# A change to a kernel

A Trainium2 kernel in raw Bass. Each change is traced through the code before it is run; then its result is given, and at the end why.

## The inputs

From the reference program:

~~~python
D_MODEL = 1024
BATCH = 1
SEQ = 256
DEPTH = 1
D_CONV = D_MODEL
CONV_WIDTH = 31
N_HEADS = 8
HEAD_DIM = 64
V_DIM = 2 * HEAD_DIM
ROT_DIM = HEAD_DIM // 4
ROPE_THETA = 500000.0
Q_BLOCK = 128
QK_W = N_HEADS * 2 * HEAD_DIM
V_W = N_HEADS * V_DIM
N_EXPERTS = 32
TOP_K = 4
D_FF = D_MODEL
SWIGLU_ALPHA = 1.702
SWIGLU_LIMIT = 7.0
EPS = 1e-6
IN_COLS = 2 * D_CONV + 2 * QK_W + V_W + 2 * D_MODEL
kernel_name = 'hybrid_conformer_diffattn_moe_block'
_drawn_inputs = setup_inputs
def setup_inputs(seed: int = 0) -> dict:
    key = jax.random.key(seed)
    ks = jax.random.split(key, 32)
    f32 = jnp.float32
    L = DEPTH
    def nrm(k, shape, scale):
        return jax.random.normal(k, shape, f32) * scale
    return {
        'x': nrm(ks[0], (BATCH, SEQ, D_MODEL), 1.0),
        'c': nrm(ks[1], (BATCH, D_MODEL), 1.0),
        'positions': (jnp.arange(SEQ, dtype=jnp.int32)[None, :]
                      + jax.random.randint(ks[2], (BATCH, 1), 0, 1024, dtype=jnp.int32)),
        'w_ada': nrm(ks[3], (L, D_MODEL, 6 * D_MODEL), 0.5 * D_MODEL ** -0.5),
        'b_ada': nrm(ks[4], (L, 6 * D_MODEL), 0.02),
        'norm1_g': 1.0 + nrm(ks[5], (L, D_MODEL), 0.1),
        'w_in': nrm(ks[6], (L, D_MODEL, IN_COLS), D_MODEL ** -0.5),
        'conv_w': nrm(ks[7], (L, CONV_WIDTH, D_CONV), CONV_WIDTH ** -0.5),
        'conv_b': nrm(ks[8], (L, D_CONV), 0.02),
        'conv_ln_g': 1.0 + nrm(ks[9], (L, D_CONV), 0.1),
        'conv_ln_b': nrm(ks[10], (L, D_CONV), 0.02),
        'w_conv_out': nrm(ks[11], (L, D_CONV, D_MODEL), D_CONV ** -0.5),
        'b_conv_out': nrm(ks[12], (L, D_MODEL), 0.02),
        'q_norm_g': 1.0 + nrm(ks[13], (L, HEAD_DIM), 0.1),
        'k_norm_g': 1.0 + nrm(ks[14], (L, HEAD_DIM), 0.1),
        'lambda_q1': nrm(ks[15], (L, HEAD_DIM), 0.1),
        'lambda_k1': nrm(ks[16], (L, HEAD_DIM), 0.1),
        'lambda_q2': nrm(ks[17], (L, HEAD_DIM), 0.1),
        'lambda_k2': nrm(ks[18], (L, HEAD_DIM), 0.1),
        'subln_g': 1.0 + nrm(ks[19], (L, V_DIM), 0.1),
        'w_attn_out': nrm(ks[20], (L, V_W, D_MODEL), V_W ** -0.5),
        'b_gate': nrm(ks[21], (L, 2 * D_MODEL), 0.02),
        'w_o': nrm(ks[22], (L, D_MODEL, D_MODEL), D_MODEL ** -0.5),
        'norm2_g': 1.0 + nrm(ks[23], (L, D_MODEL), 0.1),
        'w_router': nrm(ks[24], (L, D_MODEL, N_EXPERTS), D_MODEL ** -0.5),
        'b_router': nrm(ks[25], (L, N_EXPERTS), 0.01),
        'w_up': nrm(ks[26], (L, N_EXPERTS, D_MODEL, 2 * D_FF), D_MODEL ** -0.5),
        'b_up': nrm(ks[27], (L, N_EXPERTS, 2 * D_FF), 0.02),
        'w_down': nrm(ks[28], (L, N_EXPERTS, D_FF, D_MODEL), D_FF ** -0.5),
        'b_down': nrm(ks[29], (L, N_EXPERTS, D_MODEL), 0.02),
    }
def setup_inputs(seed=0):
    import zlib
    import numpy as np
    out = dict(_drawn_inputs(seed))
    spreads = {}
    factors = {'conv_b': 6.231,
     'conv_ln_g': 3.539,
     'conv_ln_b': 8.0,
     'b_conv_out': 6.887,
     'q_norm_g': 4.637,
     'k_norm_g': 5.349,
     'lambda_q1': 6.327,
     'lambda_k1': 8.0,
     'lambda_q2': 6.476,
     'lambda_k2': 8.0,
     'subln_g': 2.964,
     'b_gate': 8.0,
     'b_router': 4.571,
     'b_up': 8.0,
     'b_down': 8.0}
    for name, (base, spread) in spreads.items():
        noise = np.random.default_rng([zlib.crc32(name.encode()), seed]).standard_normal(out[name].shape)
        drawn = base * np.exp(spread * noise) if base else spread * noise
        out[name] = __import__('jax').numpy.asarray(drawn.astype(out[name].dtype))
    for name, factor in factors.items():
        out[name] = (out[name] * factor).astype(out[name].dtype)
    return out
~~~

## The kernel

This version passes the check below. Parts that the changes do not touch are left out, as marked.

~~~python
import math
from contextlib import ExitStack
import concourse.bass as bass
from concourse import mybir
F32 = mybir.dt.float32
BF16 = mybir.dt.bfloat16
I32 = mybir.dt.int32
U32 = mybir.dt.uint32
ALU = mybir.AluOpType
ACT = mybir.ActivationFunctionType
AX = mybir.AxisListType.X
P = 128
T = 256
TT = T // P
D = 1024
KD = D // P
NB = 512
HEADS = 8
HD = 64
VD = 128
ROT = 16
HALF = ROT // 2
THETA = 500000.0
TAPS = 31
PAD = TAPS - 1
EXPERTS = 32
# ... lines 27 to 32 stand in the diff
PARTS = 5
MEAN_AT, VAR_AT = 2, 4
ALPHA = 1.702
LIMIT = 7.0
LAM_INIT = 0.2
SUBLN = 1.0 - LAM_INIT
BLOCKF = KD * NB
RING = 6
NSLOT = 11
# ... lines 42 to 51 left out
def build(nc, x, c, positions, w_ada, b_ada, norm1_g, w_in, conv_w, conv_b, conv_ln_g, conv_ln_b,
# ... lines 53 to 55 left out
    with ctx:
        def sb(name, shape, dt=F32):
            return ctx.enter_context(nc.sbuf_tensor(name, shape, dt))
        def sem(name):
            return ctx.enter_context(nc.semaphore(name))
# ... lines 61 to 65 left out
        u_conv = sb("u_conv", [P, KD, PAD + T])
        late = sb("late", [P, 3 * D // 2])
        ident = sb("ident", [P, P])
        unit_ends = sb("unit_ends", [1, EXPERTS], I32)
# ... lines 70 to 98 left out
        ada_bias = early[:, 0:3 * NB].rearrange("p (g n) -> p g n", g=3)
        convw_rows = early[:, 4 * NB:4 * NB + 2 * P].rearrange("p (a c) -> p a c", a=2)
        norm2_rows = early[0:4, 5 * NB:5 * NB + T]
        col_rows = early[0:64, 6 * NB:6 * NB + P]
        lam_in = early[:, 3200:3456].rearrange("p (i e) -> p i e", i=4)
        qk_g = early[:, 3456:3584].rearrange("p (i e) -> p i e", i=2)
        rot = early[:, 3584:3840].rearrange("p (i g j) -> p i g j", i=4, g=8)
        rope = early[:, 3840:3968].rearrange("p (i t j) -> p i t j", i=8, t=TT)
        qk_sq = early[:, 4 * NB:5 * NB]
        x1T = buf_d
        area_q = buf_d[:, :, :].rearrange("p a b -> p (a b)")
# ... lines 110 to 124 stand in the diff
        lgT_sb = area_k[:, 64:64 + T]
# ... lines 126 to 136 stand in the diff
        gate2 = area_k[:, 1616:1616 + NB]
        xg_scale, xg_shift = (area_k[:, 2128 + KD * i:2128 + KD * i + KD].rearrange("p (g r) -> p r g", r=2) for i in range(2))
        rstd2 = area_k[:, 2144:2144 + TT]
        ebias = late[0:3 * EXPERTS, :].bitcast(BF16)
        ebias_f, ebias_r = (slot(HEAD_SLOT, D * i, D * i + D)[0:3 * EXPERTS, :] for i in range(2))
        modrow2 = late[:, 0:2 * NB].rearrange("p (a n) -> p a n", a=2)
# ... lines 143 to 157 left out
        thr = small([EXPERTS, T // SLOTS])
        above = small([EXPERTS, T // SLOTS])
# ... lines 160 to 189 left out
        iota_e = small([P, UCOLS])
        iota_s = small([P, GROUPS, SLOTS])
# ... lines 192 to 194 left out
        PS = [ctx.enter_context(nc.psum_tensor(f"bank{i}", [P, NB], F32)) for i in range(8)]
        UP, GX, DOWN, TR = PS[0], PS[1], PS[2], PS[3]
        Y = [[PS[4], PS[5]], [PS[6], PS[7]]]
        blk_full = [sem(f"blk_full{i}") for i in range(RING)]
        w_full = [sem(f"w_full{i}") for i in range(NSLOT)]
        chunk_used = [sem(f"chunk{j}_used") for j in range(CHUNKS)]
        in_c, in_x, in_rows, in_cols, in_small, in_bias, in_moe, in_eb, in_rows2 = (
            sem(n) for n in ("in_c", "in_x", "in_rows", "in_cols", "in_small", "in_bias", "in_moe",
                             "in_eb", "in_rows2"))
        made = sem("constants_made")
        zeroed = sem("bias_rows_zeroed")
        c_ready, ada_done, xT_done = (sem(n) for n in ("c_ready", "ada_done", "xT_done"))
        place_ready, ends_ready, warm = sem("place_ready"), sem("ends_ready"), sem("sqrt_table_warm")
        conv_in = [sem(f"conv_rows{i}_in") for i in range(4)]
        row_done, row_kept, col_done, mod1_ready, vec_done, quarter_done, lo_full, lo_free = (
            sem(n) for n in ("row_done", "row_kept", "col_done", "mod1_ready", "vec_done", "quarter_done",
                             "lo_full", "lo_free"))
        xn_ready, h1T_low, h1T_high = (sem(n) for n in ("xn_ready", "h1T_low", "h1T_high"))
        bank_full = [sem(f"bank_full{i}") for i in range(4)]
        bank_free = [sem(f"bank_free{i}") for i in range(4)]
        glu_sig, qk_ready, rope_ready, rope_arg = (sem(n) for n in ("glu_sig", "qk_ready", "rope_ready", "rope_arg"))
        act_step, dve_step, x_ssq = sem("act_step"), sem("dve_step"), sem("x_ssq")
        sc_full, s_max, exp_done, pa_ready, o_ready = (
            sem(n) for n in ("sc_full", "s_max", "exp_done", "pa_ready", "o_ready"))
        on_ready, lam_arg = (
            sem(n) for n in ("on_ready", "lam_arg"))
        conv_done, csq_ready, ln_ready, sw_sig, swish_ready = (
            sem(n) for n in ("conv_done", "csq_ready", "ln_ready", "sw_sig", "swish_ready"))
        gate_ready, mixed, h_sq, h_rms, ws_ready, b2_done, pos0_ready = (
            sem(n) for n in ("gate_ready", "mixed", "h_sq", "h_rms", "ws_ready", "b2_done", "pos0_ready"))
        lg_ready, tw_ready, routed_ready, comb_ready, m_ready, oh_ready, units_ready = (
# ... lines 226 to 233 stand in the diff
        out_left, out_right, stored, u_step = sem("out_left"), sem("out_right"), sem("stored"), sem("u_step")
        def block_of(w, col):
            return w[0, :, col:col + NB].rearrange("(k p) n -> p k n", p=P)
        def ada_block(col, i):
            return w_ada[0, :, col:col + 4 * NB].rearrange("(p k) n -> p k n", k=KD)[:, 2 * i:2 * i + 2, :]
        FIRST_ADA, FIRST_CONV = (0, 2, 3, 5), (1, 4)
# ... lines 240 to 244 left out
        blocks += [ada_block(4 * NB, i) for i in range(4)]
        QK0 = len(blocks)
        blocks += [block_of(w_in, NB * i) for i in range(4, 8)]
        ADA0[1] = len(blocks)
        blocks += [ada_block(8 * NB, i) for i in range(4)]
        V0 = len(blocks)
        blocks += [block_of(w_in, NB * i) for i in range(8, 10)]
        GATE0 = len(blocks)
        blocks += [block_of(w_in, NB * i) for i in range(10, 14)]
        COUT0 = len(blocks)
        blocks += [block_of(w_conv_out, 0), block_of(w_conv_out, NB)]
        AOUT0 = len(blocks)
        blocks += [block_of(w_attn_out, 0), block_of(w_attn_out, NB)]
        WO0 = len(blocks)
        blocks += [block_of(w_o, 0), block_of(w_o, NB)]
# ... lines 260 to 275 left out
        def chunk_slot(e, j):
            return (CHUNKS * e + j) % NSLOT
        def chunk_landed(e, j):
            return 16 * ((CHUNKS * e + j) // NSLOT + 1)
        def wslot(e, j):
            return slot(SLOT_ORDER[chunk_slot(e, j)])
        def up_chunk(e, g):
            return wslot(e, g).rearrange("p (r n) -> p r n", r=2)
        def down_chunk(e, h):
            return wslot(e, 4 + h).rearrange("p (g r n) -> p g r n", g=2, r=2)
        def up_group(flat, g):
            return flat.rearrange("p (h c b q) -> p h b c q", h=2, b=2, q=4)[:, g // 2, g % 2, :, :]
# ... lines 288 to 310 left out
        OT_USE = use_of["oT", 0]
# ... lines 312 to 317 left out
        units_bank, units_full = PS[END_USE % 4], sem("units_full")
# ... lines 319 to 346 left out
        def conv_bank(k):
            return PS[4 + k] if k < 4 else bank(CONV_USE + k)
        def full(eng, use):
            eng.wait_ge(bank_full[use % 4], use // 4 + 1)
        def freed(eng, use):
            eng.wait_ge(bank_free[use % 4], use // 4 + 1)
# ... lines 353 to 358 stand in the diff
            sp.dma_start(cT[:], c.rearrange("b (p k) -> p (b k)", k=KD)).then_inc(in_c, 16)
            sp.dma_start(x_tok[:], x[0].rearrange("(t p) d -> p t d", p=P)).then_inc(in_x, 16)
            for i in range(4):
                for m in range(2):
                    n, dst, src = first_ada(i, m)
                    sp.dma_start(dst, src).then_inc(blk_full[place(n)], 16)
                for h in range(2):
                    src = w_in[0, T * i:T * i + T, D * h:D * h + NB].rearrange("(k p) n -> p k n", p=P)
                    sp.dma_start(first_conv(i)[:, :, h, :], src).then_inc(conv_in[i], 16)
                if i == 0:
                    sp.wait_ge(zeroed, 1)
                    for m in range(2):
                        rows = b_ada[0, D * m:D * m + D].rearrange("(i j c) -> j i c", i=4, j=2)
                        dst = ada_bias[64 * m:64 * m + 64:32, 0, :].rearrange("j (i c) -> j i c", i=4)
                        sp.dma_start(dst, rows).then_inc(in_rows, 16)
            for n, src in enumerate(blocks):
# ... lines 375 to 377 left out
                dst = blk(n, src.shape[1])
                for half in range(parts_of(n)):
                    pair = parts_of(n) == 2
                    sp.dma_start(dst[:, :, T * half:T * half + T] if pair else dst,
                                 src[:, :, half, :] if pair else src).then_inc(blk_full[place(n)], 16)
            def load_chunk(e, j):
                if j < 4:
                    src = w_up[0, e, 2 * P * j:2 * P * j + 2 * P, :].rearrange("(p r) n -> p (r n)", r=2)
                    dst = wslot(e, j)
                else:
                    src = w_down[0, e, NB * (j - 4):NB * (j - 4) + NB, :].rearrange("(p r) n -> p (r n)", r=4)
                    dst = wslot(e, j)
                sp.dma_start(dst, src).then_inc(w_full[chunk_slot(e, j)], 16)
# ... lines 391 to 411 left out
            for e in range(EXPERTS - 1):
                end = sp.value_load(unit_ends[0:1, e:e + 1], min_val=e + 1, max_val=UCOLS - 1)
                for j in range(CHUNKS):
                    n = CHUNKS * e + j + NSLOT
                    if n < CHUNKS * EXPERTS:
                        sp.wait_ge(chunk_used[j], end)
                        load_chunk(n // CHUNKS, n % CHUNKS)
            for tt in range(TT):
                sp.wait_ge(out_left, tt + 1)
                sp.dma_start(out[0, tt * P:(tt + 1) * P, 0:NB], x_tok[:, tt, 0:NB]).then_inc(stored, 16)
            sp.wait_ge(stored, 16 * 2 * TT)
        @block.gpsimd
        def _(pool):
            g = nc.gpsimd
            n = 0
            def step(ins):
                nonlocal n
                n += 1
                ins.then_inc(made, 1)
                pool.wait_ge(made, n)
# ... lines 432 to 450 left out
            step(g.iota(thr[:], pattern=[[SLOTS, T // SLOTS]], base=0, channel_multiplier=0,
# ... lines 452 to 457 left out
            step(g.iota(iota_e[:], pattern=[[1, UCOLS]], base=0, channel_multiplier=0,
                        allow_small_or_imprecise_dtypes=True))
            step(g.iota(iota_s[:], pattern=[[0, GROUPS], [1, SLOTS]], base=0, channel_multiplier=0,
# ... lines 461 to 467 left out
            def parts(dst, src, rest, sem_, n):
                part(g.tensor_copy(dst[0:96, :], src[0:96, :]), sem_, n + 1)
                part(g.tensor_tensor(rest[0:96, :], src[0:96, :], dst[0:96, :], ALU.subtract), sem_, n + 2)
                for q in (1, 2):
                    rows = slice(32 * q, 32 * q + 32)
                    part(g.tensor_copy(dst[rows, :], rest[rows, :]), sem_, n + 2 + q)
                part(g.tensor_tensor(dst[64:96, :], rest[64:96, :], dst[64:96, :], ALU.subtract), sem_, n + PARTS)
# ... lines 475 to 477 left out
            for piece in range(3):
                src = b_up[0, :, D * piece:D * piece + D] if piece < 2 else b_down[0]
                dst = ebias[:, D * piece:D * piece + D]
                for q in range(3):
                    pool.dma_start(ebias_f[32 * q:32 * q + 32, :], src).then_inc(in_eb, 16)
                if piece == 0:
                    pool.wait_ge(swish_ready, KD)
                    for i in range(2):
                        for q in range(4):
                            pool.dma_start(gate1[32 * q:32 * q + 32, NB * i:NB * i + NB],
# ... lines 488 to 490 left out
                                           modrow2[64 + 32 * i:96 + 32 * i, 1, :]).then_inc(mod_ready, 16)
                    pool.wait_ge(mod_ready, 16 * 12)
                pool.wait_ge(in_eb, 48 * (piece + 1))
                parts(dst, ebias_f, ebias_r, ebias_ready, PARTS * piece)
            pool.wait_ge(h_sq, 4)
            g.tensor_copy(place_s, iota_s).then_inc(place_ready, 1)
# ... lines 497 to 502 stand in the diff
            s = nc.scalar
            def load(dst, src, into):
                act_e.dma_start(dst, src).then_inc(into, 16)
            act_e.wait_ge(in_c, 16)
            s.activation(c_sig[:], cT[:], ACT.Sigmoid).then_inc(act_step, 1)
# ... lines 508 to 523 left out
            s.activation(rstd[:, 0:TT], ssq[:, 0:TT], ACT.Sqrt, scale=1.0 / D, bias=eps[:]).then_inc(x_ssq, 1)
            for i in range(4):
                act_e.wait_ge(xT_done, 1 + 2 * (i // 2))
                act_e.wait_ge(mod1_ready, i + 1)
                s.activation(h1T[:, 2 * i, :], PS[2][:, T * (i % 2):T * (i % 2) + T], ACT.Identity,
                             scale=mod1[:, 1, 2 * i:2 * i + 1], bias=mod1[:, 0, 2 * i:2 * i + 1]).then_inc(h1T_low, 1)
            for i, w in enumerate((lambda_q1, lambda_k1, lambda_q2, lambda_k2)):
                load(lam_in[:, i, :], w.to_broadcast([P, HD]), in_small)
            for i, w in enumerate((q_norm_g, k_norm_g)):
                load(qk_g[:, i, :], w.to_broadcast([P, HD]), in_small)
            for tt in range(TT):
                load(pos_i[:, tt:tt + 1], positions[0, tt * P:(tt + 1) * P].rearrange("(p o) -> p o", o=1), in_small)
            def glu_gate(k):
# ... lines 537 to 541 left out
                s.activation(sg_conv[:, k % 4, :], conv_bank(k)[:, T:2 * T], ACT.Sigmoid).then_inc(glu_sig, 1)
            for k in range(5):
                glu_gate(k)
            load(br_b[:], b_router.to_broadcast([P, EXPERTS]), in_bias)
# ... lines 546 to 558 left out
            for i in range(8):
# ... lines 560 to 564 left out
                s.activation(qk_ss[:, 1, :], qk_ss[:, 0, :], ACT.Sqrt, scale=1.0 / HD, bias=eps[:]).then_inc(glu_sig, 1)
            for i in range(4):
                full(act_e, V_USE[i])
                s.copy(v_tok[:, i % 2, NB * (i // 2):NB * (i // 2) + NB], bank(V_USE[i])[:, :]).then_inc(
                    bank_free[V_USE[i] % 4], 1)
            for i in range(8):
                full(act_e, QKT_USE + i)
                dst = (qT if i < 4 else kT)[:, 2 * (i % 4):2 * (i % 4) + 2, :]
                s.copy(dst, bank(QKT_USE + i)[:, :].rearrange("p (h t) -> p h t", h=2)).then_inc(
                    bank_free[(QKT_USE + i) % 4], 1)
            def keep_aT(h):
                use = aT_use(h)
                full(act_e, use)
                s.copy(aT[:], bank(use)[:, 0:384]).then_inc(bank_free[use % 4], 1)
# ... lines 579 to 584 left out
            for h in range(HEADS):
                par = h % 2
                act_e.wait_ge(s_max, h + 1)
                for part in range(2):
                    sc = PS[4 + 2 * par + part]
                    for blk_q, (a, b) in enumerate(((0, P), (P, 3 * P))):
                        at = 2 * blk_q + part
                        s.activation(pr[:, par, part, a:b], sc[:, a:b], ACT.Exp, scale=HD ** -0.5,
                                     bias=smax[:, par, at:at + 1], accum_out=ssum[:, par, at:at + 1]).then_inc(exp_done, 1)
# ... lines 594 to 605 left out
                if h == VAR_AT:
                    full(act_e, VAR_USE)
                    s.activation(ln_std[:], bank(VAR_USE)[:, 0:T], ACT.Sqrt, scale=1.0 / D, bias=eps[:]).then_inc(
                        bank_free[VAR_USE % 4], 1)
                if h == VAR_AT + 1:
                    act_e.wait_ge(ln_ready, 1)
                    for k in range(KD):
                        s.activation(u_conv[:, k, 0:T], conv_acc[:, k, :], ACT.Sigmoid, scale=cols[:, 8 + k:9 + k],
# ... lines 614 to 617 left out
            s.activation(rstd[:], ssq[:], ACT.Sqrt, scale=1.0 / VD, bias=eps[:]).then_inc(o_ready, 1)
            for i in range(2):
                s.activation(gates[:, KD * i:KD * i + KD, :], gates[:, KD * i:KD * i + KD, :], ACT.Sigmoid).then_inc(gate_ready, 1)
            for i in range(4):
                full(act_e, OT_USE + i)
                s.activation(oT[:, 4 * (i % 2):4 * (i % 2) + 4, P * (i // 2):P * (i // 2) + P],
                             bank(OT_USE + i)[:, :].rearrange("p (k t) -> p k t", k=4), ACT.Copy,
                             scale=cols[:, 25:26]).then_inc(bank_free[(OT_USE + i) % 4], 1)
            def square(tt, half):
                freed(act_e, WO_USE + 2 * tt + half)
                if tt or half:
                    act_e.wait_ge(h_sq, 2 * tt + half)
                s.activation(junk, x_tok[:, tt, NB * half:NB * half + NB], ACT.Square,
                             accum_out=h_ss[:, half, tt:tt + 1]).then_inc(h_sq, 1)
            def keep_x1T(i):
                tt, half = i // 2, i % 2
                full(act_e, X1T_USE[i])
                s.copy(x1T[:, 4 * half:4 * half + 4, P * tt:P * tt + P],
# ... lines 636 to 644 left out
            for tt in range(TT):
                s.activation(rstd2[:, tt:tt + 1], h_ss[:, 1, tt:tt + 1], ACT.Sqrt, scale=1.0 / D,
                             bias=h_bias[:, tt:tt + 1]).then_inc(h_rms, 1)
            full(act_e, LGT_USE)
            s.copy(lgT_sb, bank(LGT_USE)[:, 0:T]).then_inc(bank_free[LGT_USE % 4], 1)
            act_e.wait_ge(lg_ready, 1)
            for tt in range(TT):
                s.activation(tw[:, TOPK * tt:TOPK * tt + TOPK], top[:, tt, 0:TOPK], ACT.Exp, bias=top_neg[:, tt:tt + 1],
                             accum_out=tsum[:, tt:tt + 1]).then_inc(tw_ready, 1)
                s.activation(ex[:, tt, :], lg[:, tt, :], ACT.Exp, bias=top_neg[:, tt:tt + 1]).then_inc(tw_ready, 1)
            act_e.wait_ge(gathered, 1)
            s.copy(xg, GX[:, 0:T]).then_inc(xs_ready, 1)
# ... lines 657 to 671 stand in the diff
                act_e.wait_ge(out_right, tt + 1)
                act_e.dma_start(out[0, tt * P:(tt + 1) * P, NB:D], x_tok[:, tt, NB:D]).then_inc(stored, 16)
        @block.vector
        def _(dve):
            v = nc.vector
            n = 0
            def step(ins):
                nonlocal n
                n += 1
                ins.then_inc(dve_step, 1)
                dve.wait_ge(dve_step, n)
# ... lines 683 to 686 left out
            v.tensor_tensor(c_act[:], c_sig[:].unsqueeze(2).to_broadcast([P, KD, 32]),
                            cT[:].unsqueeze(2).to_broadcast([P, KD, 32]), ALU.mult).then_inc(c_ready, 1)
# ... lines 689 to 693 left out
            for i in range(4):
                dve.wait_ge(row_done, i + 1)
                v.tensor_tensor(modrow[:, P * i:P * i + P], PS[0][:, 0:P], ada_bias[:, 0, P * i:P * i + P],
                                ALU.add).then_inc(row_kept, 1)
# ... lines 698 to 701 left out
                at = slice(2 * i, 2 * i + 2)
                step(v.tensor_copy(mod1[:, 0, at], PS[0][:, P:P + 64:32]))
                v.scalar_tensor_tensor(mod1[:, 1, at], PS[0][:, P + 64:2 * P:32], 1.0, cols[:, 32 + 2 * i:34 + 2 * i],
                                       ALU.add, ALU.mult).then_inc(mod1_ready, 1)
                dve.wait_ge(mod1_ready, i + 1)
                dve.wait_ge(xT_done, 2 + 2 * (i // 2))
                v.tensor_scalar(h1T[:, 2 * i + 1, :], PS[3][:, T * (i % 2):T * (i % 2) + T], mod1[:, 1, 2 * i + 1:2 * i + 2],
                                mod1[:, 0, 2 * i + 1:2 * i + 2], ALU.mult, ALU.add).then_inc(h1T_high, 1)
# ... lines 710 to 712 left out
            def ada_row(gi):
# ... lines 714 to 716 left out
                v.tensor_tensor(modrow2[:, gi, :], bank(use)[:, :], ada_bias[:, 1 + gi, :], ALU.add).then_inc(bank_free[use % 4], 1)
# ... lines 718 to 721 left out
            def tap(k, w):
                at = KD * w + k
# ... lines 724 to 791 left out
            for i in range(8):
                use = QK_USE + i
                tt, col, which = i % 2, NB * ((i // 2) % 2), i // 4
                dst = (q_tok, k_tok)[which][:, tt, col:col + NB].rearrange("p (g e) -> p g e", g=8)
                dve.wait_ge(glu_sig, KD + 2 * i + 1)
                v.tensor_reduce(qk_ss[:, 0, :], qk_sq.rearrange("p (g e) -> p g e", g=8), axis=AX,
                                op=ALU.add).then_inc(qk_ready, 1)
                dve.wait_ge(glu_sig, KD + 2 * i + 2)
                step(v.reciprocal(qk_ss[:, 1, :], qk_ss[:, 1, :]))
                v.tensor_tensor(dst, bank(use)[:, :].rearrange("p (g e) -> p g e", g=8),
                                qk_ss[:, 1, :].unsqueeze(2).to_broadcast([P, 8, HD]), ALU.mult).then_inc(bank_free[use % 4], 1)
# ... lines 803 to 812 left out
                v.tensor_tensor(x2, rot[:, 2, :, :], rot[:, 3, :, :], ALU.add).then_inc(qk_ready, 1)
# ... lines 814 to 825 left out
            v.scalar_tensor_tensor(by_chunk[:, 1, :, :, :], columns(1, 0), 1.0, gain, ALU.add, ALU.mult).then_inc(
# ... lines 827 to 840 left out
            for h in range(HEADS):
                par = h % 2
                dve.wait_ge(sc_full, h + 1)
                for blk_q, (a, b) in enumerate(((0, P), (P, 3 * P))):
                    for part in range(2):
                        at = 2 * blk_q + part
# ... lines 847 to 864 left out
                if h == MEAN_AT:
                    full(dve, MEAN_USE)
                    v.scalar_tensor_tensor(conv_acc[:], bank(MEAN_USE)[:, 0:T].unsqueeze(1).to_broadcast([P, KD, T]),
                                           -1.0 / D, conv_acc[:], ALU.mult, ALU.add).then_inc(bank_free[MEAN_USE % 4], 1)
                if h == MEAN_AT - 1:
                    dve.wait_ge(conv_done, KD)
                    v.tensor_reduce(ln_std[:], conv_acc[:].rearrange("p k t -> p t k"), axis=AX,
                                    op=ALU.add).then_inc(conv_sum, 1)
                if h == VAR_AT - 1:
                    dve.wait_ge(csq_ready, 1)
                    v.tensor_reduce(ln_std[:], u_conv[:, :, 0:T].rearrange("p k t -> p t k"), axis=AX,
                                    op=ALU.add).then_inc(conv_sum, 1)
# ... lines 877 to 888 left out
            v.tensor_tensor(o_tok[:].rearrange("p t (h e) -> p (t h) e", h=HEADS),
                            o_tok[:].rearrange("p t (h e) -> p (t h) e", h=HEADS),
                            rstd[:].unsqueeze(2).to_broadcast([P, 16, VD]), ALU.mult).then_inc(on_ready, 1)
# ... lines 892 to 897 left out
            v.tensor_tensor(wr_sum[0:1, :], wr_sum[0:1, :], br_b[0:1, :], ALU.add).then_inc(ws_ready, 1)
            v.tensor_tensor(wr[:], wr[:], mod2[:, 1, :].unsqueeze(2).to_broadcast([P, KD, EXPERTS]), ALU.mult).then_inc(ws_ready, 1)
# ... lines 900 to 908 left out
            for i in range(4):
# ... lines 910 to 915 left out
                v.tensor_tensor(mixT[:, 2 * i:2 * i + 2, :], m, ga, ALU.add).then_inc(mixed, 1)
            dve.wait_ge(mod_ready, 16 * 12)
            def add_branch(tt, half):
# ... lines 919 to 922 left out
                v.tensor_tensor(x_tok[:, tt, cs], x_tok[:, tt, cs], bank(use)[:, :], ALU.add).then_inc(bank_free[use % 4], 1)
# ... lines 924 to 927 left out
            v.tensor_scalar(h_bias[:], h_ss[:, 0, :], 1.0 / D, EPS, ALU.mult, ALU.add).then_inc(h_rms, 1)
# ... lines 929 to 940 left out
            for tt in range(TT):
                ins = v.scalar_tensor_tensor(lg[:, tt, :], bank(LG_USE)[:, EXPERTS * tt:EXPERTS * tt + EXPERTS], rstd2[:, tt:tt + 1],
                                             b2[:], ALU.mult, ALU.add)
# ... lines 944 to 952 left out
            places = (P, TT * TOPK, EXPERTS)
            step(v.tensor_tensor(comb4, iota_e[:, 0:EXPERTS].unsqueeze(1).to_broadcast(places),
                                 topn[:].unsqueeze(2).to_broadcast(places), ALU.is_equal))
# ... lines 956 to 959 left out
            v.tensor_scalar(pos0[:], bank(RK_USE)[:, T + 4:T + 4 + TT], -ROUTED, None, ALU.add).then_inc(pos0_ready, 1)
# ... lines 961 to 965 left out
            ins.then_inc(pick_ready, 1)
            e = slice(0, EXPERTS)
            step(v.tensor_scalar(above[:], thr[:], ecol[e, 0:1], None, ALU.is_lt))
            step(v.tensor_reduce(ecol[e, 1:2], above[:], axis=AX, op=ALU.add))
            v.tensor_copy(m_col[:, 0:1], ecol[e, 1:2]).then_inc(m_ready, 1)
            v.tensor_scalar(rankT, bank(RK_USE)[0:EXPERTS, 0:T], -ROUTED, None, ALU.add).then_inc(bank_free[RK_USE % 4], 1)
# ... lines 972 to 976 left out
            full(dve, END_USE)
            v.tensor_copy(unit_ends[:], bank(END_USE)[0:1, 32:32 + EXPERTS]).then_inc(ends_ready, 1)
            v.tensor_copy(ecol[:, 3:5], bank(END_USE)[0:3 * EXPERTS, 0:2]).then_inc(bank_free[END_USE % 4], 1)
            freed(dve, END_USE)
            dve.wait_ge(ends_ready, 1)
            step(v.tensor_scalar(u_end, iota_e[0:3 * EXPERTS, :], ecol[:, 3:4], None, ALU.is_ge))
# ... lines 983 to 996 stand in the diff
            v.tensor_copy(uwt, b[:, 128:128 + TT * UCOLS].rearrange("p (t u) -> p t u", t=TT)).then_inc(units_ready, 1)
            dve.wait_ge(units_ready, 2)
            def make_pick(u):
                for tt in range(TT):
# ... lines 1001 to 1035 stand in the diff
        @block.tensor
        def _(pe):
            t = nc.tensor
            def wait_block(n):
                pe.wait_ge(blk_full[place(n)], 16 * loads_before[n])
            def ada_rows(use, n0, i):
                wait_block(n0 + i)
                for k in (2 * i, 2 * i + 1):
                    for gi in range(4):
                        ins = t.matmul(bank(use)[32 * gi:32 * gi + 32, :], c_act[:, k, :], blk(n0 + i, 2)[:, k % 2, NB * gi:NB * gi + NB],
# ... lines 1046 to 1066 left out
            def conv_rows(i, tiles):
                for k in tiles:
                    for half in range(2):
                        for kk in range(2):
                            ins = t.matmul(PS[4 + k][:, T * half:T * half + T], first_conv(i)[:, kk, half, P * k:P * k + P],
# ... lines 1072 to 1109 left out
            for k in range(4, KD):
# ... lines 1111 to 1114 left out
                for half in range(2):
                    at = T * half + P * (k % 2)
# ... lines 1117 to 1126 left out
            def channels(use, n, c, j, rhs):
                at = P * (2 * c + j)
# ... lines 1129 to 1191 left out
            for h in range(HEADS):
# ... lines 1193 to 1197 left out
                for blk_q, (a, b) in enumerate(((0, P), (P, 3 * P))):
                    for part in range(2):
                        rows = slice(HD * part, HD * part + HD)
# ... lines 1201 to 1263 left out
            def turn_x1(i):
                use, tt, half = X1T_USE[i], i // 2, i % 2
# ... lines 1266 to 1271 left out
            def seed(tt, i):
                t.matmul(Y[tt][i][:, :], ident[:], x_tok[:, tt, NB * i:NB * i + NB], start=True, stop=True, skip_group_check=True)
# ... lines 1274 to 1280 left out
            for r in range(2):
                for g in range(GROUPS):
# ... lines 1283 to 1306 left out
            def gather():
                for tt in range(TT):
                    for g in range(GROUPS):
                        ins = t.matmul(GX[SLOTS * g:SLOTS * g + SLOTS, 0:T], pick[:, tt, :], x_tok[:, tt, T * g:T * g + T],
                                       start=(tt == 0), stop=(tt == TT - 1))
                ins.then_inc(gathered, 1)
            def transpose_halves(bank_, at, src):
# ... lines 1314 to 1320 stand in the diff
                        ins = t.matmul(Y[tt][i][:, :], Cmb[rows, P * tt:P * tt + P], oe[rows, :], start=False, stop=True,
# ... lines 1322 to 1328 stand in the diff
                return up_group(ebias[:, 0:2 * D], g)
            def down_bias(g):
                return ebias[:, 2 * D + NB * (g // 2):2 * D + NB * (g // 2) + NB]
            e = slice(0, EXPERTS)
            fill(pe, GA_USE)
            pe.wait_ge(pick_ready, 1)
# ... lines 1335 to 1342 left out
            pe.wait_ge(xs_ready, 1)
            transpose_halves(GX, T, xg).then_inc(xt_done, 1)
# ... lines 1345 to 1352 left out
            t.matmul(b[:, 0:TT * UCOLS].rearrange("p (t u) -> p t u", t=TT), down_b[:],
                     ubase.unsqueeze(1).to_broadcast([EXPERTS, TT, UCOLS]), start=True, stop=False)
            for tt in range(TT):
                t.matmul(b[:, UCOLS * tt:UCOLS * tt + UCOLS], rankT[:, P * tt:P * tt + P], onehot_b[e, :], start=False,
                         stop=(tt == TT - 1))
            freed(pe, CT_USE)
            for tt in range(TT):
                ins = t.matmul(b[:, P + UCOLS * tt:P + UCOLS * tt + UCOLS], combT[:, P * tt:P * tt + P], onehot[e, :],
                               start=True, stop=True)
# ... lines 1362 to 1393 stand in the diff
                    pe.wait_ge(w_full[chunk_slot(e, 4 + h)], chunk_landed(e, 4 + h))
                    for g in range(2):
                        at = SLOTS * (2 * h + g)
                        for i in range(2):
                            for r in range(2):
                                rows = slice(SLOTS * (2 * i + r), SLOTS * (2 * i + r) + SLOTS)
# ... lines 1400 to 1415 stand in the diff
def kernel(**inputs):
    import numpy as _np
    import concourse.bacc as _bacc
    from concourse.bass_utils import run_bass_kernel_spmd as _run
    nc = _bacc.Bacc("TRN2", target_bir_lowering=False, num_devices=1)
    arrays, args = {}, []
# ... lines 1422 to 1429 left out
~~~

## The check

Each version is built for the chip and then run in the instruction-level simulator with its race detector on. The run must end, and the outputs must be finite and agree with the reference within bounds. A version can fail by a data race, a semaphore race, a deadlock, NaN or inf, wrong values, a read of memory that it has not written, or a refusal by the build. The simulator fills memory that was never written with NaN and refuses most reads of bytes that still belong to an earlier tile. The race detector takes semaphore waits and drains, with what follows from them, as order. Queue order serves between TensorE's matmuls and transposes, except in the row-tile case below; on another engine it does not order a compute instruction's write after an earlier compute instruction's read, whatever the distance. It also counts as data races, when nothing orders them, two engines on one PSUM bank and 32-partition quadrant, reads included; two matmuls from different row tiles of one tiling mode into one bank and quadrant; and two Pool instructions in which different Q7 cores both read or both write the same 16 partitions, the cores being counted from each operand's start partition. A wait on an engine's compute instruction covers its earlier compute instructions. Most reads of SBUF or PSUM bytes last written under another tensor's name are refused, padding included.

## Change 1, to the kernel above

~~~diff
--- before.py
+++ after.py
@@ -27,6 +27,7 @@
 TOPK = 4
 SLOTS = 32
 UCOLS = 64
+QUEUE = 4
 GROUPS = P // SLOTS
 CHUNKS = 6
 EPS = 1e-6
@@ -110,15 +111,15 @@
         area_k = u_conv[:, :, :].rearrange("p a b -> p (a b)")
         Cmb = area_q[:, 0:T]
         xgT = area_q[:, T:2 * T].rearrange("p (r s) -> p r s", r=2)
-        act = area_q[:, 512:768]
-        actT = area_q[:, 768:1024].rearrange("p (r s) -> p r s", r=2)
-        xg = area_q[:, 1024:1280]
+        queue = area_q[:, 512:512 + QUEUE * T]
+        actT = area_q[:, 1792:2048].rearrange("p (r s) -> p r s", r=2)
+        xg = area_q[:, 1536:1792]
         combT = area_q[0:EXPERTS, 512:512 + T]
         rankT = area_q[0:EXPERTS, 768:768 + T // 2].bitcast(BF16)
         ubase = area_q[0:EXPERTS, 896:896 + UCOLS // 2].bitcast(BF16)
         onehot_b = area_q[0:3 * EXPERTS, 928:928 + UCOLS // 2].bitcast(BF16)
         u_end = area_q[0:3 * EXPERTS, 960:960 + UCOLS]
-        oe = area_q[:, 1536:2048]
+        oe = area_k[:, 848:848 + NB]
         pick = area_k[:, 0:TT * SLOTS].rearrange("p (t s) -> p t s", t=TT)
         pickw = area_k[:, 64:64 + TT * P].rearrange("p (t s) -> p t s", t=TT)
         junk = area_k[:, 64:64 + NB]
@@ -126,11 +127,11 @@
         lg = area_k[:, 320:384].rearrange("p (t e) -> p t e", t=TT)
         onehot = area_k[0:3 * EXPERTS, 384:384 + UCOLS]
         place_s = area_k[:, 448:448 + P].rearrange("p (g s) -> p g s", g=GROUPS)
-        sel = area_k[0:3 * EXPERTS, 576:576 + SLOTS // 2].bitcast(BF16)
+        sel_up = area_k[0:3 * EXPERTS, 576:576 + SLOTS // 2].bitcast(BF16)
+        sel_down = area_k[0:3 * EXPERTS, 2146:2146 + SLOTS // 2].bitcast(BF16)
         glu = area_k[:, 592:848]
         comb4 = glu.rearrange("p (k e) -> p k e", e=EXPERTS)
-        lin = area_k[:, 848:1104]
-        sg = area_k[:, 1104:1360]
+        act = glu
         upos = area_k[:, 1360:1488].rearrange("p (t u) -> p t u", t=TT)
         uwt = area_k[:, 1488:1616].rearrange("p (t u) -> p t u", t=TT)
         gate1 = area_k[:, 592:592 + D]
@@ -226,8 +227,11 @@
             sem(n) for n in ("lg_ready", "tw_ready", "routed_ready", "comb_ready", "m_ready",
                              "oh_ready", "units_ready"))
         mod_ready, ebias_ready, conv_sum = (sem(n) for n in ("mod_ready", "ebias_ready", "conv_sum"))
-        pick_ready, pickw_ready, sel_ready, gathered, xs_ready, xt_done, xm_ready, cmb_ready = (
-            sem(n) for n in ("pick_ready", "pickw_ready", "sel_ready", "gathered", "xs_ready", "xt_done", "xm_ready", "cmb_ready"))
+        pick_ready, pickw_ready, gathered, xs_ready, xt_done, xm_low, xm_ready, cmb_ready = (
+            sem(n) for n in ("pick_ready", "pickw_ready", "gathered", "xs_ready", "xt_done", "xm_low", "xm_ready", "cmb_ready"))
+        sel_up_ready, sel_down_ready, up_read, glu_read, cmb_read = (
+            sem(n) for n in ("sel_up_ready", "sel_down_ready", "up_read", "glu_read", "cmb_read"))
+        act_kept = sem("act_kept")
         glu_ready, sg_ready, act_ready, t_done, actT_ready, oe_ready, combined = (
             sem(n) for n in ("glu_ready", "sg_ready", "act_ready", "t_done", "actT_ready", "oe_ready", "combined"))
         UP_DONE, DOWN_DONE = chunk_used[3], chunk_used[5]
@@ -353,6 +357,15 @@
         def fill(pe, use):
             if use >= 4:
                 pe.wait_ge(bank_free[use % 4], use // 4)
+        up_pairs = UP[:, :].rearrange("p (f two) -> p f two", two=2)
+        def expert_end(eng, e):
+            return eng.value_load(unit_ends[0:1, e:e + 1], min_val=e + 1, max_val=UCOLS - 1)
+        def run_end(first, end):
+            n = (end - first).with_bounds(min_val=1, max_val=T // SLOTS)
+            more = ((n - 1) >> 2).with_bounds(min_val=0, max_val=1)
+            return (first + (n - more * (n - QUEUE)).with_bounds(min_val=1, max_val=QUEUE)).with_bounds(min_val=1, max_val=UCOLS - 1)
+        def queued(u, first):
+            return queue[:, bass.ds((u - first).with_bounds(min_val=0, max_val=QUEUE - 1) * T, T)]
         block = ctx.enter_context(nc.Block())
         @block.sync
         def _(sp):
@@ -497,6 +510,7 @@
             pool.wait_ge(bank_full[LGT_USE % 4], LGT_USE // 4 + 1)
             g.memset(Cmb, 0.0).then_inc(cmb_ready, 1)
             g.memset(oe, 0.0).then_inc(oe_ready, 1)
+            g.memset(queue[:, 3 * T:4 * T], 0.0).then_inc(up_read, 1)
         MADE = 1 + 1 + 1 + 1 + 2 + 1 + 2 * TT + 2 + 3 + 2 + (1 + 2) + 1 + 1 + HALF + 1
         @block.scalar
         def _(act_e):
@@ -657,15 +671,28 @@
             full(act_e, CT_USE)
             s.copy(combT, bank(CT_USE)[0:EXPERTS, 0:T]).then_inc(bank_free[CT_USE % 4], 1)
             act_e.wait_ge(ends_ready, 1)
-            count = act_e.value_load(unit_ends[0:1, EXPERTS - 1:EXPERTS], min_val=EXPERTS, max_val=UCOLS - 1)
-            with act_e.Fori(0, count) as u:
-                act_e.wait_ge(glu_ready, u + 1)
-                s.activation(sg, glu, ACT.Sigmoid, scale=ALPHA).then_inc(sg_ready, 1)
+            def up_part(u, first):
                 act_e.wait_ge(gathered, u + 2)
                 s.copy(xg, GX[:, 0:T]).then_inc(xs_ready, 1)
+                act_e.wait_ge(glu_read, u + 1)
+                s.activation(glu, glu, ACT.Sigmoid, scale=ALPHA).then_inc(sg_ready, 1)
+                act_e.wait_ge(act_ready, u + 1)
+            def down_part(u, first):
+                s.copy(act, queued(u, first)).then_inc(act_kept, 1)
                 act_e.wait_ge(t_done, u + 1)
                 s.copy(actT, TR[:, 0:T].rearrange("p (r s) -> p r s", r=2)).then_inc(actT_ready, 1)
+                act_e.wait_ge(cmb_read, u + 1)
                 s.copy(Cmb, TR[:, T:2 * T]).then_inc(cmb_ready, 1)
+            begin = 0
+            for e in range(EXPERTS):
+                end = expert_end(act_e, e)
+                with act_e.Fori(begin, end, QUEUE) as first:
+                    last = run_end(first, end)
+                    with act_e.Fori(first, last) as u:
+                        up_part(u, first)
+                    with act_e.Fori(first, last) as u:
+                        down_part(u, first)
+                begin = end
             for tt in range(TT):
                 act_e.wait_ge(combined, 2 * tt + 2)
                 s.copy(x_tok[:, tt, NB:D], Y[tt][1][:, :]).then_inc(out_right, 1)
@@ -983,14 +1010,18 @@
             step(v.scalar_tensor_tensor(onehot, iota_e[0:3 * EXPERTS, :], ecol[:, 4:5], u_end, ALU.is_ge, ALU.subtract))
             v.tensor_copy(onehot_b, onehot).then_inc(oh_ready, 1)
             v.scalar_tensor_tensor(ubase, iota_e[e, :], ecol[e, 4:5], onehot[e, :], ALU.subtract, ALU.mult).then_inc(oh_ready, 1)
-            v.tensor_copy(sel, onehot[:, 0:1].to_broadcast([3 * EXPERTS, SLOTS])).then_inc(sel_ready, 1)
-            def apply_mod(link, at, done):
-                seen = GX[:, T:2 * T].rearrange("p (r g s) -> p r g s", r=2, g=GROUPS)
-                to = xgT.rearrange("p r (g s) -> p r g s", g=GROUPS)
-                link(v.tensor_tensor(to, seen, xg_scale.unsqueeze(3).to_broadcast([P, 2, GROUPS, SLOTS]), ALU.mult), at)
-                v.tensor_tensor(to, to, xg_shift.unsqueeze(3).to_broadcast([P, 2, GROUPS, SLOTS]), ALU.add).then_inc(done, 1)
+            v.tensor_copy(sel_up, onehot[:, 0:1].to_broadcast([3 * EXPERTS, SLOTS])).then_inc(sel_up_ready, 1)
+            v.tensor_copy(sel_down, onehot[:, 0:1].to_broadcast([3 * EXPERTS, SLOTS])).then_inc(sel_down_ready, 1)
+            def apply_mod(link, at, half, done):
+                pair = slice(2 * half, 2 * half + 2)
+                seen = GX[:, T:2 * T].rearrange("p (r g s) -> p r g s", r=2, g=GROUPS)[:, :, pair, :]
+                to = xgT.rearrange("p r (g s) -> p r g s", g=GROUPS)[:, :, pair, :]
+                places = [P, 2, 2, SLOTS]
+                link(v.tensor_tensor(to, seen, xg_scale[:, :, pair].unsqueeze(3).to_broadcast(places), ALU.mult), at)
+                v.tensor_tensor(to, to, xg_shift[:, :, pair].unsqueeze(3).to_broadcast(places), ALU.add).then_inc(done, 1)
             dve.wait_ge(xt_done, 1)
-            apply_mod(lambda ins, at: step(ins), 0, xm_ready)
+            apply_mod(lambda ins, at: step(ins), 0, 0, xm_low)
+            apply_mod(lambda ins, at: step(ins), 0, 1, xm_ready)
             dve.wait_ge(units_full, 1)
             b = units_bank
             v.tensor_copy(upos, b[:, 0:TT * UCOLS].rearrange("p (t u) -> p t u", t=TT)).then_inc(units_ready, 1)
@@ -1001,35 +1032,51 @@
                     ins = v.tensor_scalar(pick[:, tt, :], place_s[:, 0, :], upos[:, tt, bass.ds(u, 1)], rstd2[:, tt:tt + 1],
                                           ALU.is_equal, ALU.mult)
                 ins.then_inc(pick_ready, 1)
-            def make_sel(u):
-                v.tensor_copy(sel, onehot[:, bass.ds(u, 1)].to_broadcast([3 * EXPERTS, SLOTS])).then_inc(sel_ready, 1)
-            count = dve.value_load(unit_ends[0:1, EXPERTS - 1:EXPERTS], min_val=EXPERTS, max_val=UCOLS - 1)
-            PER_UNIT = 3
-            with dve.Fori(0, count) as u:
-                def link(ins, k):
-                    ins.then_inc(u_step, 1)
-                    dve.wait_ge(u_step, u * PER_UNIT + k)
-                dve.wait_ge(xt_done, u + 1)
+            def make_sel(dst, u, ready):
+                v.tensor_copy(dst, onehot[:, bass.ds(u, 1)].to_broadcast([3 * EXPERTS, SLOTS])).then_inc(ready, 1)
+            def make_pickw(u):
                 for tt in range(TT):
                     ins = v.tensor_scalar(pickw[:, tt, :], place_s.rearrange("p a s -> p (a s)"),
                                           upos[:, tt, bass.ds(u, 1)], uwt[:, tt, bass.ds(u, 1)],
                                           ALU.is_equal, ALU.mult)
                 ins.then_inc(pickw_ready, 1)
+            make_pickw(0)
+            PER_UNIT = 2
+            def up_part(u, first):
+                def link(ins, k):
+                    ins.then_inc(u_step, 1)
+                    dve.wait_ge(u_step, u * PER_UNIT + k)
+                lin = queued(u, first)
                 make_pick(u + 1)
+                dve.wait_ge(xt_done, u + 2)
+                dve.wait_ge(chunk_used[1], u + 1)
+                apply_mod(link, 1, 0, xm_low)
                 dve.wait_ge(UP_DONE, u + 1)
-                pairs = UP[:, :].rearrange("p (f two) -> p f two", two=2)
-                v.tensor_scalar(glu, pairs[:, :, 0], LIMIT, None, ALU.min).then_inc(glu_ready, 1)
-                link(v.tensor_scalar(lin, pairs[:, :, 1], LIMIT, -LIMIT, ALU.min, ALU.max), 1)
+                v.tensor_scalar(glu, up_pairs[:, :, 0], LIMIT, None, ALU.min).then_inc(glu_ready, 1)
+                v.tensor_scalar(lin, up_pairs[:, :, 1], LIMIT, -LIMIT, ALU.min, ALU.max).then_inc(up_read, 1)
+                apply_mod(link, 2, 1, xm_ready)
                 dve.wait_ge(glu_ready, u + 1)
-                link(v.scalar_tensor_tensor(lin, lin, 1.0, glu, ALU.add, ALU.mult), 2)
+                dve.wait_ge(up_read, u + 2)
+                v.scalar_tensor_tensor(lin, lin, 1.0, glu, ALU.add, ALU.mult).then_inc(glu_read, 1)
+                make_sel(sel_up, u + 1, sel_up_ready)
                 dve.wait_ge(sg_ready, u + 1)
-                v.tensor_tensor(act, lin, sg, ALU.mult).then_inc(act_ready, 1)
-                dve.wait_ge(gathered, u + 2)
-                make_sel(u + 1)
-                dve.wait_ge(xt_done, u + 2)
-                apply_mod(link, 3, xm_ready)
+                v.tensor_tensor(lin, lin, glu, ALU.mult).then_inc(act_ready, 1)
+            def down_part(u):
+                dve.wait_ge(t_done, u + 1)
+                make_pickw(u + 1)
                 dve.wait_ge(DOWN_DONE, u + 1)
                 v.tensor_tensor(oe, DOWN[:, :], gate2, ALU.mult).then_inc(oe_ready, 1)
+                make_sel(sel_down, u + 1, sel_down_ready)
+            begin = 0
+            for e in range(EXPERTS):
+                end = expert_end(dve, e)
+                with dve.Fori(begin, end, QUEUE) as first:
+                    last = run_end(first, end)
+                    with dve.Fori(first, last) as u:
+                        up_part(u, first)
+                    with dve.Fori(first, last) as u:
+                        down_part(u)
+                begin = end
             for tt in range(TT):
                 dve.wait_ge(combined, 2 * tt + 1)
                 v.tensor_copy(x_tok[:, tt, 0:NB], Y[tt][0][:, :]).then_inc(out_left, 1)
@@ -1314,7 +1361,7 @@
                 for r in range(2):
                     ins = t.transpose(bank_[:, at + P * r:at + P * r + P], src.rearrange("p (c r) -> p r c", r=2)[:, r, :], ident[:])
                 return ins
-            def combine(done=None):
+            def combine(read=None, done=None):
                 for tt in range(TT):
                     for i in range(2):
                         rows = slice(P // 2 * i, P // 2 * i + P // 2)
@@ -1322,7 +1369,9 @@
                                        skip_group_check=True)
                         if done is not None:
                             ins.then_inc(done, 1)
-            def bias_rows(bank_, groups, rows):
+                if read is not None:
+                    ins.then_inc(read, 1)
+            def bias_rows(bank_, groups, sel, rows):
                 for g in groups:
                     t.matmul(bank_[SLOTS * g:SLOTS * g + SLOTS, :], sel, rows(g), start=True, stop=False)
             def up_bias(g):
@@ -1362,32 +1411,39 @@
             ins.then_inc(units_full, 1)
             pe.wait_ge(ebias_ready, 3 * PARTS)
             pe.wait_ge(ends_ready, 1)
-            def unit(e, u):
+            def up_rows(e, j):
+                w = up_chunk(e, j)
+                pe.wait_ge(w_full[chunk_slot(e, j)], chunk_landed(e, j))
+                for r in range(2):
+                    for g in range(GROUPS):
+                        ins = t.matmul(UP[SLOTS * g:SLOTS * g + SLOTS, :], xgT[:, r, SLOTS * j:SLOTS * j + SLOTS],
+                                       up_group(w[:, r, :], g), start=False, stop=(j == 3 and r == 1))
+                ins.then_inc(chunk_used[j], 1)
+            def up_part(e, u):
+                pe.wait_ge(xm_low, u + 1)
+                pe.wait_ge(sel_up_ready, u + 1)
+                pe.wait_ge(up_read, u + 1)
+                bias_rows(UP, range(GROUPS), sel_up, up_bias)
+                up_rows(e, 0)
+                up_rows(e, 1)
                 pe.wait_ge(xm_ready, u + 1)
-                pe.wait_ge(sel_ready, u + 1)
-                bias_rows(UP, range(GROUPS), up_bias)
-                for j in range(4):
-                    w = up_chunk(e, j)
-                    pe.wait_ge(w_full[chunk_slot(e, j)], chunk_landed(e, j))
-                    for r in range(2):
-                        for g in range(GROUPS):
-                            ins = t.matmul(UP[SLOTS * g:SLOTS * g + SLOTS, :], xgT[:, r, SLOTS * j:SLOTS * j + SLOTS],
-                                           up_group(w[:, r, :], g), start=False, stop=(j == 3 and r == 1))
-                    ins.then_inc(chunk_used[j], 1)
-                pe.wait_ge(oe_ready, u + 1)
-                pe.wait_ge(cmb_ready, u + 1)
-                combine()
-                pe.wait_ge(units_ready, 2)
-                bias_rows(DOWN, (0, 2), down_bias)
                 pe.wait_ge(pick_ready, u + 2)
                 gather()
+                up_rows(e, 2)
+                pe.wait_ge(xs_ready, u + 2)
+                transpose_halves(GX, T, xg).then_inc(xt_done, 1)
+                up_rows(e, 3)
+            def down_part(e, u):
                 pe.wait_ge(pickw_ready, u + 1)
+                pe.wait_ge(cmb_ready, u + 1)
                 for tt in range(TT):
                     t.transpose(TR[:, T + P * tt:T + P * tt + P], pickw[:, tt, :], ident[:])
-                pe.wait_ge(act_ready, u + 1)
+                pe.wait_ge(act_kept, u + 1)
                 transpose_halves(TR, 0, act).then_inc(t_done, 1)
-                pe.wait_ge(xs_ready, u + 2)
-                transpose_halves(GX, T, xg).then_inc(xt_done, 1)
+                pe.wait_ge(oe_ready, u + 1)
+                combine(read=cmb_read)
+                pe.wait_ge(sel_down_ready, u + 1)
+                bias_rows(DOWN, (0, 2), sel_down, down_bias)
                 pe.wait_ge(actT_ready, u + 1)
                 for h in range(2):
                     w = down_chunk(e, h)
@@ -1400,16 +1456,21 @@
                                 ins = t.matmul(DOWN[rows, :], actT[:, r, at:at + SLOTS], w[:, g, r, NB * i:NB * i + NB],
                                                start=(r == 1 and h == 0 and g == 0), stop=(h == 1 and g == 1))
                     ins.then_inc(chunk_used[4 + h], 1)
+            pe.wait_ge(units_ready, 2)
             begin = 0
             for e in range(EXPERTS):
-                end = pe.value_load(unit_ends[0:1, e:e + 1], min_val=e + 1, max_val=UCOLS - 1)
-                with pe.Fori(begin, end) as u:
-                    unit(e, u)
+                end = expert_end(pe, e)
+                with pe.Fori(begin, end, QUEUE) as first:
+                    last = run_end(first, end)
+                    with pe.Fori(first, last) as u:
+                        up_part(e, u)
+                    with pe.Fori(first, last) as u:
+                        down_part(e, u)
                 begin = end
             pe.wait_ge(xm_ready, begin + 1)
             pe.wait_ge(cmb_ready, begin + 1)
             pe.wait_ge(oe_ready, begin + 1)
-            combine(combined)
+            combine(done=combined)
 _INS = ['x', 'c', 'positions', 'w_ada', 'b_ada', 'norm1_g', 'w_in', 'conv_w', 'conv_b', 'conv_ln_g', 'conv_ln_b',
         'w_conv_out', 'b_conv_out', 'q_norm_g', 'k_norm_g', 'lambda_q1', 'lambda_k1', 'lambda_q2', 'lambda_k2',
         'subln_g', 'w_attn_out', 'b_gate', 'w_o', 'norm2_g', 'w_router', 'b_router', 'w_up', 'b_up', 'w_down', 'b_down']
~~~

### Trace

1. The hunks in order:
   - `QUEUE = 4`.
   - Views: `queue` 512:1536, `xg` 1536:1792 and `actT` 1792:2048 of `area_q`. `oe` moves to `area_k` 848:1360, `sel` splits into `sel_up` 576:592 and `sel_down` 2146:2162, `act = glu` (592:848), and `lin`, `sg` go.
   - Semaphores: `sel_ready` goes; `xm_low`, `sel_up_ready`, `sel_down_ready`, `up_read`, `glu_read`, `cmb_read`, `act_kept` come.
   - Helpers `expert_end`, `run_end`, `queued`.
   - Pool: a memset of queue slot 3 increments `up_read`.
   - ScalarE, VectorE and TensorE loops split into `up_part` and `down_part`, in runs of up to four units per expert. `apply_mod` works by halves.

2. Layout. `area_k` is 8*(30+256) = 2288 wide, so `sel_down` fits after `rstd2` (2144:2146). `oe` ends at 1360, where `upos` starts. No storage is added. Among the old names over the queue are `x1T` (all four slots), `combT` (slot 0) and `rankT`, `ubase`, `onehot_b`, `u_end` (slot 1). TensorE reads the matmul operands among them before `units_full`. The first `lin` write follows `dve.wait_ge(UP_DONE, u + 1)`, a later TensorE instruction. `u_end` is read by a stepped VectorE instruction. Closed.

3. Does Pool overwrite live data? `oe` lies over `gate1` (592:1616). Pool has waited for `mod_ready` 192, `h_sq` 4 and LGT's `bank_full` before `g.memset(oe, 0.0)`. The gated branch is already in `x_tok` when its squares and x1 transposes run, so its reads precede. Slot 3 (1280:1536) is x1T's block 5; the transposed logits use all of x1T and come before LGT's full. Closed by the LGT wait, as far as the printed lines go.

4. Run arithmetic. For one unit, n = 1, `more` = 0 and last = first+1. For n = 4, (3>>2) = 0, last = first+4. For n = 5, `more` = 1 and 5-(5-4) = 4; the next trip has n = 1. For n = 8 there are two runs of 4. Each result is inside its declared bounds, and u-first is 0..3, so `queued` stays in 512:1536. T // SLOTS = 8 bounds n, since an expert gets each token at most once. All three engines load the same ends after `ends_ready`. How the builder lowers a stepped register loop and a product of two registers is not printed.

5. `up_read`: can two increments meet one wait? Pool gives 1, and VectorE's first increment needs UP_DONE 1, which needs TensorE past `pe.wait_ge(up_read, u + 1)` at 1. So Pool's is always first. For u=1, TensorE needs 2, given by the `lin` read of UP; that covers the earlier `glu` read. `oe_ready` and `cmb_ready` start from Pool in the same ordered way. Closed.

6. xgT and GX, u=0:
   - TensorE waits `xm_low` 1, runs chunks 0 and 1 (columns 0:64), waits `xm_ready` 1 and `pick_ready` 2, and gathers (`gathered` 2).
   - ScalarE copies GX to xg, giving `xs_ready` 2. TensorE transposes into GX 256:512 (`xt_done` 2) and runs chunk 3.
   - VectorE rewrites the low columns after `xt_done` 2 and `chunk_used[1]` 1, and the high columns after UP_DONE 1.

   Could the next gather hit GX while VectorE reads it? `pe.wait_ge(xm_ready, u + 1)` precedes `gather()`, and at u=1 it needs 2, the high half's last instruction. ScalarE's read ends before `xs_ready`, and VectorE's begins after `xt_done`. No two engines meet in the bank. `pick` for u+1 is written after VectorE saw `xt_done` u+1, which follows the previous gather.

7. `glu` in place. VectorE writes `glu`, waits `glu_ready` and `up_read`, then makes (lin+1)*glu and signals `glu_read`. ScalarE then replaces `glu` by its sigmoid; VectorE waits `sg_ready` and multiplies. The formula is kept. Is the next `glu` write ordered after the multiply's read? Queue order would not serve, but `apply_mod(link, 1, ...)` waits on `u_step` 2u+1, from a later VectorE instruction, which covers the multiply. Closed by `dve.wait_ge(u_step, u * PER_UNIT + k)`. The links number two per unit, matching `PER_UNIT = 2`.

8. `act` over `glu`. ScalarE's first `s.copy(act, queued(u, first))` follows `act_ready` for every unit of the run, so VectorE's reads of `glu` are over. A second copy follows `t_done`, so TensorE has read the first. The next run's `glu` write follows VectorE's DOWN_DONE wait, after those transposes. The same chain ends ScalarE's reads of queue slots before `lin` reuses them: `act_kept`, TensorE, DOWN_DONE.

9. Down part, u=0 and later:
   - `pickw` for 0 is made before the loop, after the `units_ready` 2 wait, so `upos` and `uwt` have landed. Its successor is made after `t_done`, whose TensorE instruction follows the pickw transposes.
   - TR: TensorE waits `cmb_ready` u+1 before writing; ScalarE's copy from TR of u-1 gives that value.
   - Cmb: `combine(read=cmb_read)` reads the old Cmb and oe, then ScalarE overwrites Cmb after `cmb_read` u+1.
   - oe: written after DOWN_DONE u+1, which follows the combine.
   - DOWN: the next bias rows follow `oe_ready` u+2, after VectorE's read.
   - actT: rewritten after `t_done`, past the earlier down matmuls in TensorE order; the Trainium skill's TensorE page states that matmuls complete in program order.

   The first combine adds zeros times zeros.

10. Selections. `sel_up` is rewritten after UP_DONE u+1, past its bias matmuls; `sel_down` after DOWN_DONE u+1. Each starts at 1 and the waits ask u+1. The final index u+1 is at most 63, inside 64 columns.

11. First use of the banks. Could UP or DOWN still hold routing results? `pe.wait_ge(units_ready, 2)` now stands before the loop, so VectorE's reads of the units bank are over, and CT's copy was waited for by `freed(pe, CT_USE)`. The earlier users of UP and TR are partly left out; VectorE's reads before `xm_low` are covered by it.

12. Deadlock. At TensorE up u, `pick_ready` u+2 needs VectorE to enter up u, which needs only u-1 finished. `xs_ready` needs ScalarE past `act_ready` u, from VectorE's up u-1, which needs `xt_done` u+1 and UP_DONE u, both already issued. In a down part TensorE needs `act_kept`, then `oe_ready` u+1 from the earlier down, then `actT_ready`; ScalarE needs only `t_done`, then `cmb_read`. No cycle. SP waits `chunk_used[j]` for `end`, and every unit increments each of the six chunks once, so over two runs the count reaches `end` only after the last use of the weights. The tail waits begin+1 match one initial value plus one per unit.

13. Operands. The halved `apply_mod` has free dims 2, 2, 32, no more dims than before; `pair` slices the g axis of `xg_scale`. Each VectorE tensor instruction has at most one PSUM tensor input. The Pool memset is in SBUF. Combine's row halves go to separate Y banks.

14. Weighing: no fault stands. The riskiest new access is the `act` copy over `glu`, closed by `act_e.wait_ge(act_ready, u + 1)`; next is the gather into GX beside split halves, closed by `xm_ready`. The remaining doubt is the lowering of the register expressions. A pass is forecast.

Verdict before the run: it passes the check (chance of passing: 80 in 100).

### Result

The version passed the check. It also gave the right result on a Trainium2 chip.

## Why change 1 passed

A near version failed with a data race:

~~~text
RaceCondition: Single-core race (core 0)
WRITE(u_conv) without proper synchronization with prior op READ(u_conv) which is DVE instruction #723, but this WRITE is only synchronized with DVE instructions through #721.
Prior Instruction I-6335 : DVE TensorTensor wait:S[sg_ready]>=R[DVE_tmp_6296] out=[dt.float32@buf_d_set:R[DVE_tmp_6316][[2048, 128], [1, 256]]] in=[dt.float32@buf_d_set:R[DVE_tmp_6316][[2048, 128], [1, 256]], dt.float32@u_conv_set+592:[[2288, 128], [1, 256]]] op=AluOpType.mult  update:S[act_ready]++1
[cut]
~~~

From that version to this one:

~~~diff
--- before.py
+++ after.py
@@ -677,6 +677,6 @@
                 act_e.wait_ge(glu_read, u + 1)
                 s.activation(glu, glu, ACT.Sigmoid, scale=ALPHA).then_inc(sg_ready, 1)
+                act_e.wait_ge(act_ready, u + 1)
             def down_part(u, first):
-                act_e.wait_ge(act_ready, u + 1)
                 s.copy(act, queued(u, first)).then_inc(act_kept, 1)
                 act_e.wait_ge(t_done, u + 1)
~~~

The place most easily broken is the shared bytes `area_k[:, 592:848]`, named both `glu` and `act`. In the up part VectorE reads them in `v.tensor_tensor(lin, lin, glu, ALU.mult).then_inc(act_ready, 1)`; in the down part ScalarE overwrites them with `s.copy(act, queued(u, first)).then_inc(act_kept, 1)`. The down parts of a run start after all its up parts, so the first copy must follow the multiply of the run's last unit.

In this version ScalarE's `up_part` ends with `act_e.wait_ge(act_ready, u + 1)`, so it leaves the up loop only when every multiply of the run has finished.

The near version had that wait at the head of `down_part`. There the first copy of a run waits on `act_ready` only for the first unit's multiply. ScalarE's `glu_read` waits cover the later ones except the last, so with two or more units the last unit's multiply may still be reading `glu`. The message fits: the prior read is the multiply that updates `act_ready`, reading `u_conv_set+592`, instruction #723, while the write is ordered only through #721. The write is not named, but of the other writes of these bytes in the loops, the next clamp into `glu` is ordered after the multiply by its `u_step` wait and the next sigmoid by its `glu_read` wait, so it is the `act` copy. The deciding rule, that a wait covers only what its count covers, comes from the code and the message.

The trace in hindsight. Step 8 decided it: "follows `act_ready` for every unit of the run" is the exact protection that the near version lacks. Step 7 covers the same multiply against the next `glu` write by VectorE.

The recounted values agree: `area_k` is 2288 wide, runs of five split into 4 and 1, two `u_step` increments per unit match `PER_UNIT = 2`.

Steps 3 and 11 rested partly on left-out lines, and step 6 on the first gather, whose call is left out. The pass settles the doubt about the lowering of the register expressions, left open in steps 4 and 14, for these inputs; the chip run also gave the right result.

To carry over. When a per-unit loop is split into two loops over a run and a buffer is shared between them, check that the second loop's first write waits for the last unit's reader in the first loop, not only for the matching unit's.
